# Rework of the MoE expert loop: SwiGLU product before the transpose, four-way column split of the down projection and scatter-back, a bf16 slot broadcast, and a new order of weight-stream slots

A Trainium2 kernel in Tile, reviewed for correctness before it was run.

## The reference

~~~python
import jax, jax.numpy as jnp
from jax import lax
import numpy as np
D_MODEL = 1024
BATCH = 1
SEQ = 256
DEPTH = 2
N_MIXERS = 2
CONV_WIDTH = 3
ATTN_GROUPS = ((128, 1), (512, 4), (2048, 16))
N_GROUPS = len(ATTN_GROUPS)
HEADS_PER_GROUP = 5
HEAD_DIM = 64
ATTN_WIDTH = N_GROUPS * HEADS_PER_GROUP * HEAD_DIM
ROPE_THETA = 10000.0
D_FF = 2816
N_EXPERTS = 8
TOP_K = 2
D_FF_EXPERT = 2816
RMS_EPS = 1e-6
N_EVEN = (DEPTH + 1) // 2
N_ODD = DEPTH // 2
kernel_name = "hybrid_conv_dilated_attn_moe_adaln"
def rms_norm(x, g):
    xf = x.astype(jnp.float32)
    y = xf * lax.rsqrt(jnp.mean(xf * xf, axis=-1, keepdims=True) + RMS_EPS)
    return (y * g.astype(jnp.float32)).astype(x.dtype)
def ada_params(c, w, b):
    mod = jax.nn.silu(c) @ w + b
    shift, scale, gate = jnp.split(mod, 3, axis=-1)
    return shift[:, None, :], scale[:, None, :], gate[:, None, :]
def modulated_residual(x, c, g, w_mod, b_mod, fn):
    shift, scale, gate = ada_params(c, w_mod, b_mod)
    h = rms_norm(x, g) * (1 + scale) + shift
    return x + gate * fn(h)
def rope(x, positions):
    inv_freq = ROPE_THETA ** (-jnp.arange(0, HEAD_DIM, 2, dtype=jnp.float32) / HEAD_DIM)
    ang = positions.astype(jnp.float32)[..., None] * inv_freq
    cos, sin = jnp.cos(ang)[:, :, None, :], jnp.sin(ang)[:, :, None, :]
    xf = x.astype(jnp.float32)
    x1, x2 = jnp.split(xf, 2, axis=-1)
    return jnp.concatenate([x1 * cos - x2 * sin, x2 * cos + x1 * sin], axis=-1).astype(x.dtype)
def short_conv_mixer(h, w_in, conv_w, w_out):
    b_gate, c_gate, u = jnp.split(h @ w_in, 3, axis=-1)
    v = c_gate * u
    conv = lax.conv_general_dilated(
        v, conv_w.astype(v.dtype)[:, None, :], window_strides=(1,),
        padding=[(CONV_WIDTH - 1, 0)], dimension_numbers=('NWC', 'WIO', 'NWC'),
        feature_group_count=v.shape[-1])
    return (b_gate * conv) @ w_out
def dilated_group_attention(q, k, v, dilation, steps):
    b, s, nh, dh = q.shape
    chunk = dilation * steps
    sp = -(-s // chunk) * chunk
    nb = sp // chunk
    pad = [(0, 0), (0, sp - s), (0, 0), (0, 0)]
    def to_blocks(t):
        return jnp.pad(t, pad).reshape(b, nb, steps, dilation, nh, dh)
    def with_prev(t):
        prev = jnp.pad(t[:, :-1], [(0, 0), (1, 0), (0, 0), (0, 0), (0, 0), (0, 0)])
        return jnp.concatenate([prev, t], axis=2)
    qb = to_blocks(q)
    kk = with_prev(to_blocks(k))
    vv = with_prev(to_blocks(v))
    scores = jnp.einsum('bnqrhd,bnkrhd->bnrhqk', qb, kk,
                        preferred_element_type=jnp.float32) * (dh ** -0.5)
    a = jnp.arange(steps)[:, None]
    j = jnp.arange(2 * steps)[None, :]
    band = (j >= a) & (j <= a + steps)
    not_first = jnp.arange(nb)[:, None, None] > 0
    valid = band[None] & (not_first | (j >= steps)[None])
    scores = jnp.where(valid[None, :, None, None], scores, -jnp.inf)
    lse = jax.nn.logsumexp(scores, axis=-1)
    p = jnp.exp(scores - lse[..., None])
    o = jnp.einsum('bnrhqk,bnkrhd->bnqrhd', p.astype(v.dtype), vv)
    o = o.reshape(b, sp, nh, dh)[:, :s]
    lse = lse.transpose(0, 1, 4, 2, 3).reshape(b, sp, nh)[:, :s]
    return o, lse
def dilated_attention_mixer(h, positions, w_qkv, w_o):
    b, s, _ = h.shape
    nh = N_GROUPS * HEADS_PER_GROUP
    qkv = (h @ w_qkv).reshape(b, s, 3, nh, HEAD_DIM)
    q = rope(qkv[:, :, 0], positions).reshape(b, s, N_GROUPS, HEADS_PER_GROUP, HEAD_DIM)
    k = rope(qkv[:, :, 1], positions).reshape(b, s, N_GROUPS, HEADS_PER_GROUP, HEAD_DIM)
    v = qkv[:, :, 2].reshape(b, s, N_GROUPS, HEADS_PER_GROUP, HEAD_DIM)
    outs, lses = [], []
    for g, (window, dil) in enumerate(ATTN_GROUPS):
        o, l = dilated_group_attention(q[:, :, g], k[:, :, g], v[:, :, g], dil, window // dil)
        outs.append(o)
        lses.append(l)
    alpha = jax.nn.softmax(jnp.stack(lses, axis=2), axis=2)
    o = jnp.stack(outs, axis=2) * alpha[..., None].astype(h.dtype)
    return o.reshape(b, s, ATTN_WIDTH) @ w_o
def swiglu(h, w_gate, w_up, w_down):
    return (jax.nn.silu(h @ w_gate) * (h @ w_up)) @ w_down
def moe_swiglu(h, w_router, w_gate, w_up, w_down):
    logits = jnp.einsum('bsd,de->bse', h, w_router, preferred_element_type=jnp.float32)
    top_val, top_idx = lax.top_k(logits, TOP_K)
    top_w = jax.nn.softmax(top_val, axis=-1)
    gates = jnp.sum(jax.nn.one_hot(top_idx, N_EXPERTS, dtype=jnp.float32) * top_w[..., None],
                    axis=-2).astype(h.dtype)
    out = jnp.zeros_like(h)
    for e in range(N_EXPERTS):
        out = out + gates[..., e:e + 1] * swiglu(h, w_gate[e], w_up[e], w_down[e])
    return out
def setup_inputs(seed: int = 0) -> dict:
    key = jax.random.key(seed)
    ks = jax.random.split(key, 20)
    D, F, FE, E = D_MODEL, D_FF, D_FF_EXPERT, N_EXPERTS
    def w(k, shape, fan_in, scale=1.0):
        return jax.random.normal(k, shape, jnp.float32) * (scale * fan_in ** -0.5)
    offsets = jax.random.randint(ks[2], (BATCH, 1), 0, 1024, dtype=jnp.int32)
    return {
        "x": jax.random.normal(ks[0], (BATCH, SEQ, D), jnp.float32),
        "c": jax.random.normal(ks[1], (BATCH, D), jnp.float32),
        "positions": offsets + jnp.arange(SEQ, dtype=jnp.int32)[None, :],
        "mod_w": w(ks[3], (DEPTH, 2, D, 3 * D), D, 0.5),
        "mod_b": 0.02 * jax.random.normal(ks[4], (DEPTH, 2, 3 * D), jnp.float32),
        "norm_g": 1.0 + 0.05 * jax.random.normal(ks[5], (DEPTH, 2, D), jnp.float32),
        "conv_w_in": w(ks[6], (N_EVEN, D, 3 * D), D),
        "conv_w": w(ks[7], (N_EVEN, CONV_WIDTH, D), CONV_WIDTH),
        "conv_w_out": w(ks[8], (N_EVEN, D, D), D),
        "ffn_w_gate": w(ks[9], (N_EVEN, D, F), D),
        "ffn_w_up": w(ks[10], (N_EVEN, D, F), D),
        "ffn_w_down": w(ks[11], (N_EVEN, F, D), F),
        "attn_w_qkv": w(ks[12], (N_ODD, D, 3 * ATTN_WIDTH), D),
        "attn_w_o": w(ks[13], (N_ODD, ATTN_WIDTH, D), ATTN_WIDTH),
        "router_w": w(ks[14], (N_ODD, D, E), D),
        "moe_w_gate": w(ks[15], (N_ODD, E, D, FE), D),
        "moe_w_up": w(ks[16], (N_ODD, E, D, FE), D),
        "moe_w_down": w(ks[17], (N_ODD, E, FE, D), FE),
        "final_g": 1.0 + 0.05 * jax.random.normal(ks[18], (D,), jnp.float32),
    }
def reference(x, c, positions, mod_w, mod_b, norm_g, conv_w_in, conv_w, conv_w_out,
              ffn_w_gate, ffn_w_up, ffn_w_down, attn_w_qkv, attn_w_o, router_w,
              moe_w_gate, moe_w_up, moe_w_down, final_g):
    c = c.astype(x.dtype)
    for i in range(DEPTH):
        j = i // N_MIXERS
        if i % N_MIXERS == 0:
            mixer = lambda h, j=j: short_conv_mixer(h, conv_w_in[j], conv_w[j], conv_w_out[j])
            channel = lambda h, j=j: swiglu(h, ffn_w_gate[j], ffn_w_up[j], ffn_w_down[j])
        else:
            mixer = lambda h, j=j: dilated_attention_mixer(h, positions, attn_w_qkv[j], attn_w_o[j])
            channel = lambda h, j=j: moe_swiglu(h, router_w[j], moe_w_gate[j], moe_w_up[j],
                                                moe_w_down[j])
        x = modulated_residual(x, c, norm_g[i, 0], mod_w[i, 0], mod_b[i, 0], mixer)
        x = modulated_residual(x, c, norm_g[i, 1], mod_w[i, 1], mod_b[i, 1], channel)
    return rms_norm(x, final_g)
_drawn_inputs = setup_inputs
def setup_inputs(seed=0):
    import zlib
    import numpy as np
    out = dict(_drawn_inputs(seed))
    spreads = {}
    factors = {}
    for name, (base, spread) in spreads.items():
        noise = np.random.default_rng([zlib.crc32(name.encode()), seed]).standard_normal(out[name].shape)
        drawn = base * np.exp(spread * noise) if base else spread * noise
        out[name] = __import__('jax').numpy.asarray(drawn.astype(out[name].dtype))
    for name, factor in factors.items():
        out[name] = (out[name] * factor).astype(out[name].dtype)
    return out
~~~

## The kernel before

This version passed the check below.

Parts that the change does not touch are left out, as marked.

~~~python
from collections import deque
from contextlib import ExitStack
import numpy as np
import concourse.bass as bass
import concourse.tile as tile
from concourse import mybir
from concourse._compat import with_exitstack
F32 = mybir.dt.float32
F32R = mybir.dt.float32r
BF16 = mybir.dt.bfloat16
I32 = mybir.dt.int32
AF = mybir.ActivationFunctionType
OP = mybir.AluOpType
AX = mybir.AxisListType
P = 128
D = 1024
S = 256
NT = S // P
KT = D // P
FF = 2816
NE = 8
NH = 15
HPG = 5
HD = 64
AW = NH * HD
EPS = 1e-6
PIECES = [(c, min(512, FF - c)) for c in range(0, FF, 512)]
LAST = [(0, 512, [(k, min(4, 22 - k)) for k in range(0, 22, 4)]),
        (512, 256, [(0, 8), (8, 8), (16, 6)]),
        (768, 256, [(0, 8), (8, 8), (16, 6)])]
ROUNDS = [(0, 1024), (1024, 1024), (2048, 768)]
DOWN = [(0, 1, 2), (3, 4, 5), (6, 7, 8), (9, 10)]
MAGIC = 12582912.0
BIG = 1.0e30
N_RAW = 5
N_SPLIT = 3
# ... lines 37 to 41 left out
def trunk_kernel(ctx: ExitStack, tc: tile.TileContext, a, out):
    nc = tc.nc
    ve, sc, pe, gp = nc.vector, nc.scalar, nc.tensor, nc.gpsimd
    cst = ctx.enter_context(tc.tile_pool(name="cst", bufs=1))
    pers = ctx.enter_context(tc.tile_pool(name="pers", bufs=1))
    ring = ctx.enter_context(tc.tile_pool(name="ring", bufs=2 * N_SPLIT))
    psum = ctx.enter_context(tc.tile_pool(name="psum", bufs=1, space=bass.MemoryType.PSUM))
# ... lines 49 to 51 left out
    def mm_tile():
        return psum.tile([P, 1024], F32, name="mm", tag="mm", bufs=3)
    def tp_tile():
        return psum.tile([P, 512], F32, name="tp", tag="tp", bufs=2)
    def mm(o, l, r, start, stop):
        pe.matmul(o, l, r, start=start, stop=stop, skip_group_check=True)
    conv = ExitStack()
    early = conv.enter_context(tc.tile_pool(name="conv", bufs=1))
    cin = cst.tile([P, KT], F32, name="cin")
    nc.sync.dma_start(cin, a["c"].rearrange("b (p k) -> (b p) k", p=P))
    x = pers.tile([P, NT, D], F32, name="x")
    x_in = a["x"].rearrange("b (i p) d -> p (b i) d", p=P)
    tab = pers.tile([P, 1024], F32, name="tables")
# ... lines 65 to 69 left out
    dif = cst.tile([P, P], F32, name="dif")
    gp.iota(dif, pattern=[[1, P]], base=0, channel_multiplier=-1, allow_small_or_imprecise_dtypes=True)
    ones = cst.tile([P, P], F32, name="ones")
    gp.memset(ones, 1.0)
    eps = cst.tile([P, 1], F32, name="eps")
    gp.memset(eps, 4 * EPS)
    ident = cst.tile([P, P], F32, name="ident")
    ve.tensor_scalar(ident, dif, 0.0, None, op0=OP.is_equal)
    csil = cst.tile([P, KT], F32, name="csil")
    sc.activation(csil, cin, AF.Silu)
    cb = early.tile([P, KT, 32], F32, name="cb")
    ve.tensor_copy(cb, csil[:, :, None].to_broadcast([P, KT, 32]))
    pick = [early.tile([P, P], F32, name=f"pick{n}") for n in range(2)]
# ... lines 83 to 86 left out
    warm = cst.tile([P, 1], F32, name="warm")
    sc.activation(warm, eps, AF.Sqrt)
    class Unit:
        def __init__(self, half):
            self.half = half
            self.tiles = []
        def at(self, c0, cw, n=P):
            h, c0 = divmod(c0, self.half)
            assert c0 + cw <= self.half
            return tuple(t[:n, c0:c0 + cw] for t in self.tiles[h])
    class RawUnit:
        tiles = ()
        def __init__(self, raw, pad, slot):
            self.raw, self.pad, self.slot = raw, pad, slot
        def at(self, k, c0, cw):
            return part_of(self.raw, P, k * self.pad + c0, k * self.pad + c0 + cw)
    def part_of(raw, n, c0, c1):
# ... lines 104 to 107 left out
    class Stream:
        def __init__(self):
# ... lines 110 to 113 left out
            for n in range(N_RAW):
                self.add_slot(f"raw{n}", lambda n=n: ring.tile([P, 2048], F32, name="raw", tag=f"raw{n}", bufs=1))
            self.late = deque()
            self.loaded = deque()
            self.wait = False
        def add_slot(self, tag, make, once=False):
            self.slots.append((tag, make, once))
        def add_w(self, load, half, parts):
# ... lines 122 to 143 left out
        def step(self, lo=True):
# ... lines 145 to 164 left out
            for n, c0, c1 in parts:
                hi = ring.tile([P, 1024], F32R, name="whi", tag="whi")
                lo_ = ring.tile([P, 1024], F32R, name="wlo", tag="wlo")
# ... lines 168 to 170 left out
                self.late.append(lambda lo_=lo_[:n, :c1 - c0], src=src, hi=hi[:n, :c1 - c0]:
                                 ve.tensor_sub(lo_, src, f32(hi)))
            if lo and not self.wait:
                self.finish()
        def finish(self, most=99):
# ... lines 176 to 184 left out
        def room(self):
# ... lines 186 to 191 left out
            return n + sum(len(u.tiles) for q in (self.ready, self.held) for u in q if not callable(u)) <= 2 * N_SPLIT
        def topup(self, most=99):
            n = len(self.ready)
            while self.room() and len(self.ready) - n < most:
# ... lines 196 to 212 left out
    st = Stream()
    def add_unit(w, k0, nk, c0, cw, apart=False):
        n = nk * cw
        half = 1024 // cw if n > 1024 else nk
# ... lines 217 to 224 left out
    class Mod:
# ... lines 226 to 229 left out
        def start_pe(self, pool, cols, dma=gp):
            self.acc = pool.tile([P, 512], F32, name="macc", bufs=2)
# ... lines 232 to 252 left out
        def start_ab(self):
            self.acc_ab = pers.tile([P, 2, 2, 512], F32, name="acc_ab")
# ... lines 255 to 257 left out
        def start_rows(self, dma=gp):
            self.A, self.B = (lambda t: (t[:, 0], t[:, 1]))(pers.tile([P, 2, D], F32, name="rows"))
            dma.dma_start(self.A[0:1], a["norm_g"][self.l, self.j].rearrange("(o n) -> o n", o=1))
            self.gb = pers.tile([P, D], F32, name="gb")
            gp.partition_broadcast(self.gb, self.A[0:1], channels=P)
        def start_g(self):
            self.acc_g = pers.tile([P, D], F32, name="acc_g")
# ... lines 265 to 298 left out
        def rows_g(self, hs=(0, 1), tile=tp_tile):
            if hs[0] == 0:
                self.G = pers.tile([P, D], F32, name="rowG")
# ... lines 302 to 321 left out
    COLS = (D, 2 * D, 0)
# ... lines 323 to 340 left out
    def swiglu_units(wg, wu):
# ... lines 342 to 346 left out
        return us
    def ffn_order(us):
        return [us[0], us[2], us[1], us[3]] + us[4:]
    def down_units(wd):
# ... lines 351 to 361 left out
    QKV = [(AW, 512), (AW + 512, 448), (0, 512), (512, 448), (2 * AW, 512), (2 * AW + 512, 448)]
# ... lines 363 to 395 left out
    def square_sum(i, h):
        if h == 0:
            ss[i] = pers.tile([P, 2], F32, name="ss", bufs=4)
        scr = pers.tile([P, 512], F32, name="scr", tag="rtmp", bufs=3)
        sc.activation(scr, x[:, i, h * 512:h * 512 + 512], AF.Square, accum_out=ss[i][:, h:h + 1])
    def rstd_of(i, meanwhile=None):
        v = pers.tile([P, 1], F32, name="var", bufs=2)
        ve.tensor_scalar(v, ss[i][:, 0:1], ss[i][:, 1:2], 1.0 / D, op0=OP.add, op1=OP.mult)
        r = pers.tile([P, 1], F32, name="rms", bufs=2)
# ... lines 405 to 409 left out
        t = pers.tile([P, 1], F32, name="nwt", bufs=2)
        ve.scalar_tensor_tensor(t, r, v, r, op0=OP.mult, op1=OP.mult)
        y = pers.tile([P, 1], F32, name="rstd", bufs=4)
        ve.scalar_tensor_tensor(y, t, 3.0, r, op0=OP.add, op1=OP.mult)
        return y
    def modulated(i, rstd, mod, hs, h=None):
        if h is None:
            h = pers.tile([P, D], F32, name="h", tag="h", bufs=2)
# ... lines 418 to 420 left out
        return h
    def split_to(hi, lo, src):
        sc.activation(hi, src, AF.Copy)
        ve.tensor_sub(lo, src, f32(hi))
# ... lines 425 to 429 left out
    def new_hT():
        return (pers.tile([P, KT, S], F32R, name="hTh"), pers.tile([P, KT, S], F32R, name="hTl"))
    def residual(i, h, po, mod, squares=True):
        c = slice(h * 512, h * 512 + 512)
        tmp = pers.tile([P, 512], F32, name="rtmp", tag="rtmp", bufs=3)
# ... lines 435 to 438 left out
    def wide(po, u, xT, k0, nk, cw, first, last, then=None):
# ... lines 440 to 442 left out
        for kk, f, p in steps:
# ... lines 444 to 447 left out
            mm(o, w, xT[p == 1][:, k0 + kk], first and (kk, p) == (0, 0) and f % 2 == 0,
               last and (kk, p) == (nk - 1, 2))
    def rows(po, u, xs, first, last, cols=(0, 512)):
        n = len(xs)
        for kk, (xh, xl) in enumerate(xs):
            r = xh.shape[0]
            for c0 in cols:
# ... lines 455 to 458 left out
                mm(o, xl, wh, False, last and kk == n - 1)
    def out_proj(n_units, act, after, mid, tail=N_SPLIT, start=None, each=lambda q: None, between=None):
        first, second, both = mm_tile(), mm_tile(), mm_tile()
        po = [[both[:, :512], first[:, :512]], [second[:, :512], both[:, 512:]]]
# ... lines 463 to 498 left out
    def make_angles():
# ... lines 500 to 503 left out
        tmp = pers.tile([P, 7, n], F32, name="angle_p", tag="rtmp", bufs=3)
        rnd = pers.tile([P, 7, n], F32, name="angle_r", tag="rtmp", bufs=3)
        two = pers.tile([P, 2, n], F32, name="angle_h", tag="rtmp", bufs=3)
# ... lines 507 to 521 left out
        yield
        turn, quarter = hi, lo
        ve.tensor_reduce(turn, tmp.rearrange("p k n -> p n k"), axis=AX.X, op=OP.add)
        whole(t2, turn)
        ve.tensor_sub(turn, turn, t2)
        ve.tensor_scalar(quarter, turn, 0.25, None, op0=OP.add)
        whole(t2, quarter)
        ve.tensor_sub(quarter, quarter, t2)
# ... lines 530 to 535 left out
    def make_masks():
        for i in range(NT):
            n = (i + 1) * P
            tmp = pers.tile([P, 2, n], I32, name="mdif", tag="rtmp", bufs=3)
            di, dm = tmp[:, 0], tmp[:, 1]
            gp.iota(di, pattern=[[-1, n]], base=i * P, channel_multiplier=1)
            tmp = pers.tile([P, 4, n], F32, name="mask", tag="h", bufs=2)
            ge, mk = tmp[:, 0], tmp[:, 1:4]
            ve.tensor_scalar(ge, di, 0.0, None, op0=OP.is_ge)
            ve.scalar_tensor_tensor(mk[:, 0], di, float(P), ge, op0=OP.is_le, op1=OP.mult)
            yield
            for g, m in ((2, 3), (1, 15)):
                ve.tensor_scalar(dm, di, m, None, op0=OP.bitwise_and)
                ve.scalar_tensor_tensor(mk[:, g], dm, 0.0, ge, op0=OP.is_equal, op1=OP.mult)
            ve.tensor_scalar(masks[i], mk, -1.0, -BIG, op0=OP.add, op1=OP.mult)
            yield
    rw = cst.tile([P, KT, NE], F32, name="rw")
    col_a = cst.tile([P, KT], F32, name="col_a")
    shift = cst.tile([P, NE], F32, name="shift")
    tri = cst.tile([P, NE, NE], F32, name="tri")
    upper = cst.tile([P, P], BF16, name="upper")
    ones_b = cst.tile([P, P], BF16, name="ones_b")
    slotc = cst.tile([P, 4], F32, name="slotc")
    slot = None
    def make_routing():
        nonlocal slot
        part = cst.tile([P, 4], I32, name="part")
        gp.iota(part, pattern=[[0, 4]], base=0, channel_multiplier=1)
        ve.tensor_scalar(part, part, 31, None, op0=OP.bitwise_and)
        partf = cst.tile([P, 4], F32, name="partf")
        ve.tensor_copy(partf, part)
        gp.iota(slotc, pattern=[[32, 4]], base=1, channel_multiplier=0, allow_small_or_imprecise_dtypes=True)
        ve.tensor_add(slotc, slotc, partf)
        nc.sync.dma_start(rw, a["router_w"][0].rearrange("(k p) e -> p k e", p=P))
        gp.iota(tri, pattern=[[1, NE], [-1, NE]], base=0, channel_multiplier=0, allow_small_or_imprecise_dtypes=True)
        ve.tensor_scalar(tri, tri, 0.0, None, op0=OP.is_gt)
        ve.tensor_scalar(upper, dif, 0.0, None, op0=OP.is_gt)
        ve.memset(ones_b, 1.0)
        slot = cst.tile([P, P], F32, name="slot", tag="dif")
        gp.iota(slot, pattern=[[1, P]], base=1, channel_multiplier=0, allow_small_or_imprecise_dtypes=True)
    pool = early
    m0 = mods[0]
    for q in range(4):
        st.step()
        if q == 0:
            m0.start_pe(pool, (0, D), nc.sync)
# ... lines 582 to 587 left out
    h0 = [pers.tile([P, D], F32, name="h", tag="h", bufs=2)]
    def rows_and_product():
        m0.rows_ab(0)
        ve.scalar_tensor_tensor(h0[0][:, :512], x[:, 0, :512], rs[0], m0.A[:, :512], op0=OP.mult, op1=OP.mult)
    for i in range(NT):
        for h in range(2):
            square_sum(i, h)
        rs.append(rstd_of(i, (lambda: None, rows_and_product)[i]))
    m0.start_pe(pool, (512, D + 512))
    hT = new_hT()
    st.step(lo=False)
    ve.tensor_add(h0[0][:, :512], h0[0][:, :512], m0.B[:, :512])
    h0.append(modulated(1, rs[1], m0, (0,)))
    for i in range(NT):
        transposed(h0[i], i, 0, hT)
    st.finish()
    st.step(lo=False)
    nc.sync.dma_start(cw_rows, a["conv_w"][0].rearrange("w (j p) -> (w j) p", p=P))
    nc.sync.dma_start(pos_i, a["positions"].rearrange("b (i p) -> p (b i)", p=P))
    nc.sync.dma_start(inv_f, a["inv_freq"])
    zT = (pool.tile([P, KT, S], F32R, name="zh"), pool.tile([P, KT, S], F32R, name="zl"))
    def conv_uc(cp, up):
        cs = pool.tile([P, 4, S], F32, name="cs", tag="cz")
        sc.activation(cs, cp.rearrange("p (f t) -> p f t", f=4), AF.Copy)
        v = pool.tile([P, 4, S + 2], F32, name="v")
# ... lines 613 to 615 left out
    def conv_sum(pc, v):
        t = pool.tile([P, 4, S], F32, name="tap")
# ... lines 618 to 624 left out
    def conv_b(pc, bp, t):
        z = pool.tile([P, 4, S], F32, name="z", tag="cz")
# ... lines 627 to 700 left out
    with tc.tile_pool(name="ffn", bufs=1) as pool:
        acts = (pool.tile([P, FF // P, S], F32R, name="ah"), pool.tile([P, FF // P, S], F32R, name="al"))
# ... lines 703 to 706 left out
        for n, (c0, cw) in enumerate(PIECES):
# ... lines 708 to 723 left out
            sg = pers.tile([P, 1024], F32, name="sgh", tag="h", bufs=2)
# ... lines 725 to 764 left out
    pool = attn.enter_context(tc.tile_pool(name="attn", bufs=1))
    kT = pool.tile([P, 8, S], F32, name="kT")
    qT = pool.tile([P, 8, S], F32, name="qT")
    vv = pool.tile([P, NT, AW], F32, name="vv")
    oT = None
    pend = deque()
    def rope_post(po, i, cw, dst, b0):
        nh = cw // HD
        src = po[:, :cw].rearrange("p (h d) -> p h d", d=HD)
        r = pool.tile([P, 512], F32, name="rope", bufs=3)
        sign = -1.0 if dst is qT else 1.0
        r2 = pool.tile([P, 512], F32, name="rope2")
# ... lines 777 to 804 left out
    def scores(it):
# ... lines 806 to 811 left out
        s = pool.tile([P, 3, S], F32, name="s", bufs=3)
        mx = pool.tile([P, 1], F32, name="mx", bufs=3)
        den = pool.tile([P, 1], F32, name="den", bufs=3)
# ... lines 815 to 834 left out
    def probs_out(it):
        n = it[1] + 1
        pt = pers.tile([P, 6, P], F32, name="pt", tag="h", bufs=2)
# ... lines 838 to 859 left out
    for n, (c0, cw) in enumerate(QKV):
# ... lines 861 to 867 left out
        if n == 3:
            sc.activation(warm, eps, AF.Exp)
        def part(i, kh, u, by_pass=(), last=True, po=pos, cw=cw):
            steps = [(kk, p) for kk in range(4) for p in range(3)]
            if by_pass:
# ... lines 873 to 918 left out
    def router_scale(q):
# ... lines 920 to 924 left out
        bT.append(pool.tile([P, 4, P], F32, name="bT", tag="rope", bufs=3))
# ... lines 926 to 933 left out
    N = len(its)
    oT = new_hT()
    def turn(n):
# ... lines 937 to 951 left out
        if n == 11:
            st.topup()
        if n == 10:
            st.add_slot("acc_ab", lambda: pers.tile([P, 2048], F32, name="raw", tag="acc_ab"))
# ... lines 956 to 963 left out
    def attn_act(q, i):
        r = []
        for k in (2 * q, 2 * q + 1):
            m = P if k < 7 else HD
            r.append((oT[0][:m, k, i * P:(i + 1) * P], oT[1][:m, k, i * P:(i + 1) * P]))
        return r
    moe = hT32 = lg = pairs = sel = gates = px = None
    def attention_end():
        nonlocal moe, hT32, lg, pairs, sel, gates, px
        turn(N + 2)
        attn.close()
        moe = ctx.enter_context(tc.tile_pool(name="moe", bufs=1))
        st.add_slot("early0", lambda: moe.tile([P, 2048], F32, name="early0", tag="acts"), once=True)
        st.add_slot("early1", lambda: moe.tile([P, 2048], F32, name="early1", tag="og"), once=True)
        st.add_slot("tables", lambda: [pers.tile([P, 1024], F32, name="rawt", tag="tables"),
                                       moe.tile([P, 1024], F32, name="rawm")])
        hT32 = moe.tile([P, KT, S], F32, name="hT32", tag="rawx")
        lg = moe.tile([P, NT, NE], F32, name="lg")
        pairs = moe.tile([P, NT, 2, NE, NE], F32, name="pairs", tag="xg")
        sel = moe.tile([P, NT, NE], BF16, name="sel")
        gates = moe.tile([P, NT, NE], F32, name="gates")
        px = moe.tile([P, NT, NE], F32, name="px")
    def router(i, q, lp):
        for k in range(4 * q, 4 * q + 4):
            mm(lp[:, :NE], hT32[:, k, i * P:(i + 1) * P], rw[:, k], k == 0, k == KT - 1)
    def for_router(i, q):
        p = tp_tile().rearrange("p (k t) -> p k t", k=4)
        for k in range(4):
            pe.transpose(p[:, k], x[:, i, (4 * q + k) * P:(4 * q + k + 1) * P], ident)
        sc.activation(hT32[:, 4 * q:4 * q + 4, i * P:(i + 1) * P], p, AF.Copy)
    def choose(i, lp):
        ve.scalar_tensor_tensor(lg[:, i], lp[:, :NE], rs[i], shift, op0=OP.mult, op1=OP.add)
        l = lg[:, i]
        gt, eq = pairs[:, i, 0], pairs[:, i, 1]
        other = l[:, None, :].to_broadcast([P, NE, NE])
        own = l[:, :, None].to_broadcast([P, NE, NE])
        ve.tensor_tensor(eq, other, own, op=OP.is_equal)
        ve.tensor_tensor(gt, other, own, op=OP.is_gt)
        ve.tensor_mul(eq, eq, tri)
        ve.tensor_add(gt, gt, eq)
        rank = moe.tile([P, NE], F32, name="rank", bufs=2)
        ve.tensor_reduce(rank, gt, axis=AX.X, op=OP.add)
        ve.tensor_scalar(sel[:, i], rank, 1.5, None, op0=OP.is_lt)
    def place():
        pp = tp_tile()
        for i in range(NT):
            o = pp[:, i * NE:(i + 1) * NE]
            mm(o, upper, sel[:, i], i == 0, i == 0)
            for b in range(i):
                mm(o, ones_b, sel[:, b], False, b == i - 1)
        for i in range(NT):
            ve.scalar_tensor_tensor(px[:, i], pp[:, i * NE:(i + 1) * NE], 1.0, sel[:, i], op0=OP.add, op1=OP.mult)
    def weigh(i):
        mx = moe.tile([P, 1], F32, name="rmx", bufs=2)
        ve.tensor_reduce(mx, lg[:, i], axis=AX.X, op=OP.max, negate=True)
        ex = moe.tile([P, NE], F32, name="rex", bufs=2)
        sc.activation(ex, lg[:, i], AF.Exp, bias=mx)
        den = moe.tile([P, 1], F32, name="rden", bufs=2)
        ve.scalar_tensor_tensor(gates[:, i], ex, 1.0, sel[:, i], op0=OP.mult, op1=OP.mult, accum_out=den)
        ve.reciprocal(den, den)
        ve.tensor_scalar(gates[:, i], gates[:, i], den, None, op0=OP.mult)
    xg, Gs, GTs = {}, {}, {}
    def one_hot(pr):
        G = pers.tile([P, NT, 2, P], F32R, name="G", tag="gb")
        for i in range(NT):
            for b in range(2):
                e = 2 * pr + b
                ve.tensor_scalar(G[:, i, b], slot, px[:, i, e:e + 1], None, op0=OP.is_equal)
        Gs[pr] = G
    sums_of = rest = turn_of = None
    def turn_tile():
        turn_of.rotate()
        return turn_of[0]
    def gather(pr, ks, which, p):
        G = Gs[pr]
        for n, k in enumerate(ks):
            o = p[:, n * S:(n + 1) * S]
            for w in which:
                for i in range(NT):
                    mm(o, (hh, hl)[w][:, i, k * P:(k + 1) * P], G[:, i].rearrange("p b n -> p (b n)"),
                       w == 0 and i == 0 and n % 2 == 0, w == 1 and i == NT - 1)
    def gathered(pr, ks, p, copy):
        if pr not in xg:
            xg[pr] = moe.tile([P, KT, S], F32, name="xg", tag="xg")
        copy(xg[pr][:, ks[0]:ks[-1] + 1].rearrange("p k t -> p (k t)"), p[:, :len(ks) * S])
    def act_copy(o, i):
        sc.activation(o, i, AF.Copy)
    def spread(e):
        pxb = pers.tile([P, NT, P], F32, name="pxb", tag="rtmp", bufs=3)
        ve.tensor_copy(pxb, px[:, :, e:e + 1].to_broadcast([P, NT, P]))
        p = turn_tile()
        for i in range(NT):
            mm(p[:, i * P:(i + 1) * P], pxb[:, i], ident, i == 0, i == NT - 1)
        GT = moe.tile([P, 4, S], F32, name="GT")
        for g in range(4):
            ve.tensor_scalar(GT[:, g], p[:, :S], slotc[:, g:g + 1], None, op0=OP.is_equal)
        GTs[e] = GT
    def overflow():
        wg, wu, wd = a["moe_w_gate"][0], a["moe_w_up"][0], a["moe_w_down"][0]
        ov = moe.tile([P, FF], F32, name="ov", tag="acts")
        hs = ov[:, 2048:2560]
        wts = deque(pers.tile([P, 512], F32, name="ovw", tag="rtmp", bufs=3) for _ in range(2))
        gov = moe.tile([P, NT, NE], F32, name="gov")
        po, pg = sums_of
        for i in range(NT):
            ve.scalar_tensor_tensor(gov[:, i], px[:, i], P + 0.5, gates[:, i], op0=OP.is_gt, op1=OP.mult)
        for i in range(NT):
            hTo = ov[:, :D].rearrange("p (k t) -> p k t", t=P)
            for q in range(2):
                c = slice(q * 512, q * 512 + 512)
                ve.tensor_add(hs, f32(hh[:, i, c]), f32(hl[:, i, c]))
                p = turn_tile().rearrange("p (k t) -> p k t", k=4)
                for k in range(4):
                    pe.transpose(p[:, k], hs[:, k * P:(k + 1) * P], ident)
                sc.activation(hTo[:, 4 * q:4 * q + 4], p, AF.Copy)
            for e in range(NE):
                for f0 in range(0, FF, 256):
                    for n, w in enumerate((wg, wu)):
                        for k in range(0, KT, 2):
                            wts.rotate()
                            wt = wts[0].rearrange("p (k n) -> p k n", k=2)
                            gp.dma_start(wt, w[e, k * P:(k + 2) * P, f0:f0 + 256].rearrange("(k p) n -> p k n", p=P))
                            for kk in range(2):
                                mm(pg[:, n * 512:n * 512 + 256], hTo[:, k + kk], wt[:, kk], k + kk == 0, k + kk == KT - 1)
                    sg = ov[:, D:D + 256]
                    sc.activation(sg, pg[:, :256], AF.Silu)
                    ve.tensor_mul(sg, sg, pg[:, 512:768])
                    p = turn_tile()
                    for f in range(2):
                        pe.transpose(p[:, f * P:(f + 1) * P], sg[:, f * P:(f + 1) * P], ident)
# ... lines 1094 to 1109 left out
    def after(i, h, po):
# ... lines 1111 to 1113 left out
        elif (i, h) == (1, 1):
            hh = pers.tile([P, NT, D], F32R, name="hh", tag="hTh")
            hl = pers.tile([P, NT, D], F32R, name="hl", tag="hTl")
# ... lines 1117 to 1120 left out
        if i == 1:
            if h == 0:
                nxt[1] = pers.tile([P, D], F32, name="h", tag="h", bufs=2)
            c = slice(h * 512, h * 512 + 512)
            ve.tensor_mul(nxt[1][:, c], x[:, 1, c], A[:, c])
    def shifted(i, h):
        c = slice(h * 512, h * 512 + 512)
        ve.scalar_tensor_tensor(nxt[i][:, c], nxt[i][:, c], rs[i], B[:, c], op0=OP.mult, op1=OP.add)
    def round_h(i, h):
        c = slice(h * 512, h * 512 + 512)
        sc.activation(hh[:, i, c], nxt[i][:, c], AF.Copy)
    def remainder_h(i, h):
        c = slice(h * 512, h * 512 + 512)
        ve.tensor_sub(hl[:, i, c], nxt[i][:, c], f32(hh[:, i, c]))
    def mid(h, n):
        if (h, n) == (0, 2):
            for_router(0, 0)
        elif (h, n) == (1, 1):
            lps[0] = tp_tile()
            for q in range(2):
                router(0, q, lps[0])
        elif (h, n) == (1, 2):
            nxt[0] = pers.tile([P, D], F32, name="h", tag="h", bufs=2)
            ve.scalar_tensor_tensor(nxt[0], x[:, 0], rs[0], A, op0=OP.mult, op1=OP.mult)
            choose(0, lps[0])
            ve.tensor_add(nxt[0], nxt[0], B)
            for_router(1, 0)
            st.add_slot("rows", lambda: pers.tile([P, 2048], F32, name="raw", tag="rows"))
            st.step(lo=False)
    A, B = mods[3].A, mods[3].B
    def each(q):
        for _ in range(2):
            st.step()
    out_proj(4, attn_act, after, mid, each=each, between=attention_end)
    lp = tp_tile()
    router(1, 0, lp)
    for_router(1, 1)
    router(1, 1, lp)
    st.add_slot("rawx", lambda: moe.tile([P, 2048], F32, name="rawx", tag="rawx"))
    for n in range(2 * N_SPLIT):
        st.add_slot(f"ring{n}", lambda: [ring.tile([P, 1024], F32, name="rawr", tag=t) for t in ("whi", "wlo")])
    rs[1] = rstd_of(1, lambda: remainder_h(0, 0))
    round_h(0, 1)
    choose(1, lp)
    mods[3].rows_g((0,), mm_tile)
# ... lines 1166 to 1169 left out
    one_hot(0)
    remainder_h(1, 0)
    shifted(1, 1)
    round_h(1, 1)
    most = moe.tile([P, 1], F32, name="most")
    over = moe.tile([P, 1], I32, name="over")
    counts = moe.tile([P, NE], I32, name="counts")
    cnt = tp_tile()
    for i in range(NT):
        mm(cnt[:, :NE], ones_b, sel[:, i], i == 0, i == NT - 1)
    sums_of = deque(mm_tile() for _ in range(2))
    rest = mm_tile()
    turn_of = deque(tp_tile() for _ in range(2))
    ps = [rest, sums_of[0]]
    for q in range(2):
        gather(0, range(4 * q, 4 * q + 4), (0,), ps[q])
    remainder_h(0, 1)
    remainder_h(1, 1)
    ve.tensor_copy(counts, cnt[:, :NE])
    for q in range(2):
        gather(0, range(4 * q, 4 * q + 4), (1,), ps[q])
        gathered(0, range(4 * q, 4 * q + 4), ps[q], (act_copy, ve.tensor_copy)[q])
    st.add_slot("h", lambda: [pers.tile([P, 1024], F32, name="rawh", tag="h", bufs=2) for _ in range(2)])
    ve.tensor_reduce(most, cnt[:, :NE], axis=AX.X, op=OP.max)
    ve.tensor_scalar(over, most, P + 0.5, None, op0=OP.is_gt)
    G2 = pers.tile([P, 512], F32, name="G2", tag="acc_g")
    for h in range(2):
        r = slice(64 * h, 64 * h + 64)
        sc.activation(G2[r], mods[3].G[r, 512 * h:512 * h + 512], AF.Copy)
    fg = acts = og = n_of = None
    trans = None
    sums = moe.tile([P, NT, len(LAST)], F32, name="sums")
    def by_groups(n, fn):
        with tc.If(n > 64):
            fn(2)
            with tc.If(n > 96):
                fn(3)
    def turned(g, ss, p, nb):
        for m in range(nb):
            pe.transpose(p[:, m * P:(m + 1) * P], ss[g][:, m * P:(m + 1) * P], ident)
    def activated(g, p, r, nb):
        v = p.rearrange("p (m c) -> p m c", c=P)[:, :nb]
        sil = moe.tile([P, 4, 64], F32, name="sil", bufs=2)
        sc.activation(sil[:, :nb], v[:, :, 0:64], AF.Silu)
        ve.tensor_mul(acts[:, 8 * r:8 * r + 2 * nb, 32 * g:32 * g + 32].rearrange("p (j m) t -> p m j t", j=2),
                      sil[:, :nb].rearrange("p m (j t) -> p m j t", j=2),
                      v[:, :, 64:128].rearrange("p m (j t) -> p m j t", j=2))
    def block(n, pieces, use, between=lambda n: None):
        nonlocal trans, acts
        us = []
        late = []
        for n_, (m, some) in enumerate(pieces):
            us.append([st.get() for _ in range(m)])
            for g in range(2):
                use(g, some, us[-1])
            if n_ == 0 and trans is not None:
                r, nb, ss = trans
                if r == 0:
                    assert not any(u.slot[0] == "early0" for q in (st.ready, st.held) for u in q)
                    acts = moe.tile([P, FF // P, P], F32, name="acts")
                for g in range(2):
                    p = turn_tile()
                    turned(g, ss, p, nb)
                    activated(g, p, r, nb)
                late = [turn_tile() for _ in range(2)]
            between(n_)
        def more(g):
            if late:
                turned(g, ss, late[g - 2], nb)
            for (_, some), u in zip(pieces, us):
                use(g, some, u)
        by_groups(n, more)
        if late:
            for g in (2, 3):
                activated(g, late[g - 2], r, nb)
            trans = None
        for u in us:
            for _ in u:
                st.done()
    def groups():
        sums_of.rotate()
        bk = [sums_of[0], rest]
        return [bk[g // 2][:, g % 2 * 512:g % 2 * 512 + 512] for g in range(4)]
    def back(e, i, n):
        ps = [turn_tile(), turn_tile()]
        GT = GTs[e]
        def part(g):
            for h in range(2):
                r = slice(64 * h, 64 * h + 64)
                mm(ps[h], GT[r, g, i * P:(i + 1) * P], og[r, g], g == 0, g == 3)
        for g in range(2):
            part(g)
        by_groups(n, part)
        for h in range(2):
            c = slice(512 * h, 512 * h + 512)
            ve.scalar_tensor_tensor(x[:, i, c], ps[h], gates[:, i, e:e + 1], x[:, i, c], op0=OP.mult, op1=OP.add)
    for e in range(NE):
        pr, b = divmod(e, 2)
        n_before, n_of = n_of, nc.values_load(counts[0:1, e:e + 1], engines=[mybir.EngineType.PE], min_val=0, max_val=S)
        if e == 1:
            engines = [mybir.EngineType.PE, mybir.EngineType.Activation, mybir.EngineType.DVE, mybir.EngineType.Pool]
            flag = nc.values_load(over[0:1, 0:1], engines=engines, min_val=0, max_val=1)
            with tc.If(flag > 0):
                overflow()
        if e == NE - 2:
            fg = pers.tile([P, D], F32, name="fg", tag="gb")
            gp.dma_start(fg[0:1], a["final_g"].rearrange("(o n) -> o n", o=1))
            gp.partition_broadcast(fg, fg[0:1], channels=P)
        for r, (c0, cw) in enumerate(ROUNDS):
            bank = groups()
            N = cw // 2
            def use(g, k0, us):
                for kk in range(2):
                    k = k0 + kk
                    for j in range(4):
                        mm(bank[g][32 * j:32 * j + 32, :N], xg[pr][:, k, b * P + 32 * g:b * P + 32 * g + 32],
                           us[j // 2].at(kk, j % 2 * N, N), k == 0, k == KT - 1)
            for h in range(2):
                block(n_of, [(2, 4 * h + 2 * q) for q in range(2)], use)
                if r == 0 and e > 0:
                    back(e - 1, h, n_before)
                if (e, r, h) == (0, 0, 0):
                    for i in range(NT):
                        weigh(i)
            ss = []
            for g in range(4):
                ss.append(pers.tile([P, 512], F32, name="gu", tag="rtmp", bufs=3))
                sc.activation(ss[g][:, :N], bank[g][:, :N], AF.Copy)
            trans = r, N // P, ss
        if b == 1 and e < NE - 1:
            one_hot(pr + 1)
        if e == NE - 1:
            break
        bank = groups()
        def use(g, q, us):
            for j in range(4):
                c, f = divmod(j, 2)
                mm(bank[g][32 * j:32 * j + 32], acts[:, 2 * q + f, 32 * g:32 * g + 32], us[0].at(f, 512 * c, 512),
                   q == 0, q == FF // 256 - 1)
        for m, qs in enumerate(DOWN):
            block(n_of, [(1, q) for q in qs], use)
            if m == 0:
                spread(e)
            elif b == 1 and m < 3:
                for q in range(2 * m - 2, 2 * m):
                    p = turn_tile()
                    gather(pr + 1, (2 * q, 2 * q + 1), (0, 1), p)
                    gathered(pr + 1, (2 * q, 2 * q + 1), p, act_copy)
        og = moe.tile([P, 4, 512], F32, name="og")
        for g in range(4):
            ve.tensor_mul(og[:, g], bank[g], G2)
    e = NE - 1
    cols = [slice(c0, c0 + cw) for c0, cw, _ in LAST]
    y = pers.tile([P, NT, D], F32, name="y", tag="hTh")
    def last_back(n, i):
        c = cols[n]
        cw = c.stop - c.start
        p = turn_tile()[:, :cw]
        def part(g):
            mm(p, GTs[e][:, g, i * P:(i + 1) * P], ogs[n][:, g], g == 0, g == 3)
        for g in range(2):
            part(g)
        by_groups(n_of, part)
        ve.scalar_tensor_tensor(x[:, i, c], p, gates[:, i, e:e + 1], x[:, i, c], op0=OP.mult, op1=OP.add)
        scr = pers.tile([P, 512], F32, name="scr", tag="rtmp", bufs=3)
        sc.activation(scr[:, :cw], x[:, i, c], AF.Square, accum_out=sums[:, i, n:n + 1])
        if n < 2:
            ve.tensor_mul(y[:, i, c], x[:, i, c], fg[:, c])
    ogs = []
    for n, (c0, cw, ks) in enumerate(LAST):
        bank = groups()
        def use(g, ks, us):
            for n_, k in enumerate(ks):
                j = 32 * (k % 4)
                mm(bank[g][j:j + 32, :cw], acts[:, k, 32 * g:32 * g + 32], us[0].at(n_, 0, cw), k < 4, k + 4 >= FF // P)
        pieces = [(1, range(k, k + nk)) for k, nk in ks]
        for m in range(0, len(ks), 3):
            def between(q):
                if n > 0 and q < 2:
                    last_back(n - 1, q)
            block(n_of, pieces[m:m + 3], use, between)
            if (n, m) == (0, 0):
                spread(e)
                sc.activation(warm, eps, AF.Sqrt)
        og = moe.tile([P, 4, cw], F32, name="og", tag="xg" if n == 1 else "og")
        for g in range(4):
            ve.tensor_mul(og[:, g], bank[g][:, :cw], mods[3].G[:, cols[n]])
        ogs.append(og)
    for i in range(NT):
        last_back(len(LAST) - 1, i)
    v = moe.tile([P, NT], F32, name="v")
    r = moe.tile([P, NT], F32, name="r")
    t = moe.tile([P, NT], F32, name="t")
    ve.tensor_reduce(v, sums, axis=AX.X, op=OP.add)
    sc.activation(r, v, AF.Sqrt, bias=eps, scale=4.0 / D)
    ve.tensor_scalar(v, v, -4.0 / D, -4 * EPS, op0=OP.mult, op1=OP.add)
    ve.reciprocal(r, r)
    ve.tensor_mul(t, r, v)
    ve.tensor_mul(t, t, r)
    ve.scalar_tensor_tensor(r, t, 3.0, r, op0=OP.add, op1=OP.mult)
    last = cols[-1].start
    for i in range(NT):
        sc.activation(y[:, i, :last], y[:, i, :last], AF.Copy, scale=r[:, i:i + 1])
        ve.scalar_tensor_tensor(y[:, i, last:], x[:, i, last:], r[:, i:i + 1], fg[:, last:], op0=OP.mult, op1=OP.mult)
    to = out.rearrange("b (i p) d -> p (b i) d", p=P)
    for i in range(NT):
        nc.sync.dma_start(to[:, i, last:], y[:, i, last:])
        nc.sync.dma_start(to[:, i, :last], y[:, i, :last])
_INS = ["x", "c", "positions", "mod_w", "mod_b", "norm_g", "conv_w_in", "conv_w", "conv_w_out", "ffn_w_gate",
        "ffn_w_up", "ffn_w_down", "attn_w_qkv", "attn_w_o", "router_w", "moe_w_gate", "moe_w_up", "moe_w_down",
        "final_g"]
def build(arrays):
    import concourse.bacc as bacc
    nc = bacc.Bacc("TRN2", target_bir_lowering=False, num_devices=1)
    args = {}
    for name, arr in arrays.items():
        args[name] = nc.dram_tensor(f"in_{name}_dram", arr.shape, mybir.dt.from_np(arr.dtype),
                                    kind="ExternalInput").ap()
    out = nc.dram_tensor("out_0_dram", (1, S, D), F32, kind="ExternalOutput").ap()
# ... lines 1389 to 1400 left out
~~~

## The change

The gate and up sums of two 32-token groups are multiplied while still token-major and packed into one 128-partition tile, so one set of transposes serves two groups and only plain copies follow. The down projection accumulates both ff tiles in one PSUM quadrant per 256-column chunk. `back` then handles both token tiles at once with four K=32 row tiles in four banks. The position broadcast runs in bf16 and moves earlier in the expert. The freed SBUF becomes further weight-stream slots, topped up as soon as they are available.

~~~diff
--- before.py
+++ after.py
@@ -554,8 +554,9 @@
     shift = cst.tile([P, NE], F32, name="shift")
     tri = cst.tile([P, NE, NE], F32, name="tri")
     upper = cst.tile([P, P], BF16, name="upper")
     ones_b = cst.tile([P, P], BF16, name="ones_b")
+    ident_b = cst.tile([P, P], BF16, name="ident_b")
     slotc = cst.tile([P, 4], F32, name="slotc")
     slot = None
     def make_routing():
         nonlocal slot
@@ -570,8 +571,9 @@
         gp.iota(tri, pattern=[[1, NE], [-1, NE]], base=0, channel_multiplier=0, allow_small_or_imprecise_dtypes=True)
         ve.tensor_scalar(tri, tri, 0.0, None, op0=OP.is_gt)
         ve.tensor_scalar(upper, dif, 0.0, None, op0=OP.is_gt)
         ve.memset(ones_b, 1.0)
+        ve.tensor_copy(ident_b, ident)
         slot = cst.tile([P, P], F32, name="slot", tag="dif")
         gp.iota(slot, pattern=[[1, P]], base=1, channel_multiplier=0, allow_small_or_imprecise_dtypes=True)
     pool = early
     m0 = mods[0]
@@ -973,9 +975,8 @@
         turn(N + 2)
         attn.close()
         moe = ctx.enter_context(tc.tile_pool(name="moe", bufs=1))
         st.add_slot("early0", lambda: moe.tile([P, 2048], F32, name="early0", tag="acts"), once=True)
-        st.add_slot("early1", lambda: moe.tile([P, 2048], F32, name="early1", tag="og"), once=True)
         st.add_slot("tables", lambda: [pers.tile([P, 1024], F32, name="rawt", tag="tables"),
                                        moe.tile([P, 1024], F32, name="rawm")])
         hT32 = moe.tile([P, KT, S], F32, name="hT32", tag="rawx")
         lg = moe.tile([P, NT, NE], F32, name="lg")
@@ -1048,13 +1049,11 @@
         copy(xg[pr][:, ks[0]:ks[-1] + 1].rearrange("p k t -> p (k t)"), p[:, :len(ks) * S])
     def act_copy(o, i):
         sc.activation(o, i, AF.Copy)
     def spread(e):
-        pxb = pers.tile([P, NT, P], F32, name="pxb", tag="rtmp", bufs=3)
-        ve.tensor_copy(pxb, px[:, :, e:e + 1].to_broadcast([P, NT, P]))
         p = turn_tile()
         for i in range(NT):
-            mm(p[:, i * P:(i + 1) * P], pxb[:, i], ident, i == 0, i == NT - 1)
+            mm(p[:, i * P:(i + 1) * P], pxb[:, i], ident_b, i == 0, i == NT - 1)
         GT = moe.tile([P, 4, S], F32, name="GT")
         for g in range(4):
             ve.tensor_scalar(GT[:, g], p[:, :S], slotc[:, g:g + 1], None, op0=OP.is_equal)
         GTs[e] = GT
@@ -1144,22 +1143,23 @@
             ve.scalar_tensor_tensor(nxt[0], x[:, 0], rs[0], A, op0=OP.mult, op1=OP.mult)
             choose(0, lps[0])
             ve.tensor_add(nxt[0], nxt[0], B)
             for_router(1, 0)
-            st.add_slot("rows", lambda: pers.tile([P, 2048], F32, name="raw", tag="rows"))
-            st.step(lo=False)
+            st.topup()
     A, B = mods[3].A, mods[3].B
     def each(q):
         for _ in range(2):
-            st.step()
+            if st.slots:
+                st.step()
     out_proj(4, attn_act, after, mid, each=each, between=attention_end)
     lp = tp_tile()
     router(1, 0, lp)
     for_router(1, 1)
     router(1, 1, lp)
     st.add_slot("rawx", lambda: moe.tile([P, 2048], F32, name="rawx", tag="rawx"))
     for n in range(2 * N_SPLIT):
         st.add_slot(f"ring{n}", lambda: [ring.tile([P, 1024], F32, name="rawr", tag=t) for t in ("whi", "wlo")])
+    st.topup()
     rs[1] = rstd_of(1, lambda: remainder_h(0, 0))
     round_h(0, 1)
     choose(1, lp)
     mods[3].rows_g((0,), mm_tile)
@@ -1169,8 +1169,12 @@
     mods[3].rows_g((1,), mm_tile)
     one_hot(0)
     remainder_h(1, 0)
     shifted(1, 1)
+    st.add_slot("rows", lambda: pers.tile([P, 2048], F32, name="raw", tag="rows"))
+    st.add_slot("acc_g", lambda: [pers.tile([P, 1024], F32, name="rawa", tag="acc_g"),
+                                  moe.tile([P, 1024], F32, name="rawg")])
+    st.topup()
     round_h(1, 1)
     most = moe.tile([P, 1], F32, name="most")
     over = moe.tile([P, 1], I32, name="over")
     counts = moe.tile([P, NE], I32, name="counts")
@@ -1191,83 +1195,87 @@
         gathered(0, range(4 * q, 4 * q + 4), ps[q], (act_copy, ve.tensor_copy)[q])
     st.add_slot("h", lambda: [pers.tile([P, 1024], F32, name="rawh", tag="h", bufs=2) for _ in range(2)])
     ve.tensor_reduce(most, cnt[:, :NE], axis=AX.X, op=OP.max)
     ve.tensor_scalar(over, most, P + 0.5, None, op0=OP.is_gt)
-    G2 = pers.tile([P, 512], F32, name="G2", tag="acc_g")
-    for h in range(2):
-        r = slice(64 * h, 64 * h + 64)
-        sc.activation(G2[r], mods[3].G[r, 512 * h:512 * h + 512], AF.Copy)
-    fg = acts = og = n_of = None
+    G4 = moe.tile([P, 256], F32, name="G4")
+    for c in range(4):
+        r = slice(32 * c, 32 * c + 32)
+        sc.activation(G4[r], mods[3].G[r, 256 * c:256 * c + 256], AF.Copy)
+    fg = acts = og = n_of = pxb = None
     trans = None
     sums = moe.tile([P, NT, len(LAST)], F32, name="sums")
     def by_groups(n, fn):
         with tc.If(n > 64):
             fn(2)
             with tc.If(n > 96):
                 fn(3)
-    def turned(g, ss, p, nb):
+    def multiplied(a, bank, N):
+        for g in range(2):
+            sc.activation(a[64:, :N], bank[g][:64, :N], AF.Silu)
+            ve.tensor_mul(a[64 * g:64 * g + 64, :N], a[64:, :N], bank[g][64:, :N])
+    def turned(a, p, nb):
         for m in range(nb):
-            pe.transpose(p[:, m * P:(m + 1) * P], ss[g][:, m * P:(m + 1) * P], ident)
-    def activated(g, p, r, nb):
-        v = p.rearrange("p (m c) -> p m c", c=P)[:, :nb]
-        sil = moe.tile([P, 4, 64], F32, name="sil", bufs=2)
-        sc.activation(sil[:, :nb], v[:, :, 0:64], AF.Silu)
-        ve.tensor_mul(acts[:, 8 * r:8 * r + 2 * nb, 32 * g:32 * g + 32].rearrange("p (j m) t -> p m j t", j=2),
-                      sil[:, :nb].rearrange("p m (j t) -> p m j t", j=2),
-                      v[:, :, 64:128].rearrange("p m (j t) -> p m j t", j=2))
+            pe.transpose(p[:, m * P:(m + 1) * P], a[:, m * P:(m + 1) * P], ident)
+    def activated(h, p, r, nb):
+        v = p.rearrange("p (m g j t) -> p m g j t", g=2, j=2, t=32)[:, :nb]
+        for n, copy in enumerate((act_copy, ve.tensor_copy)):
+            g = 64 * h + 32 * n
+            copy(acts[:, 8 * r:8 * r + 2 * nb, g:g + 32].rearrange("p (j m) t -> p m j t", j=2), v[:, :, n])
     def block(n, pieces, use, between=lambda n: None):
         nonlocal trans, acts
         us = []
-        late = []
+        late = None
         for n_, (m, some) in enumerate(pieces):
             us.append([st.get() for _ in range(m)])
             for g in range(2):
                 use(g, some, us[-1])
             if n_ == 0 and trans is not None:
-                r, nb, ss = trans
+                r, nb, a_s = trans
                 if r == 0:
                     assert not any(u.slot[0] == "early0" for q in (st.ready, st.held) for u in q)
                     acts = moe.tile([P, FF // P, P], F32, name="acts")
-                for g in range(2):
-                    p = turn_tile()
-                    turned(g, ss, p, nb)
-                    activated(g, p, r, nb)
-                late = [turn_tile() for _ in range(2)]
+                p = turn_tile()
+                turned(a_s[0], p, nb)
+                activated(0, p, r, nb)
+                late = turn_tile()
             between(n_)
         def more(g):
-            if late:
-                turned(g, ss, late[g - 2], nb)
+            if late is not None and g == 2:
+                turned(a_s[1], late, nb)
             for (_, some), u in zip(pieces, us):
                 use(g, some, u)
         by_groups(n, more)
-        if late:
-            for g in (2, 3):
-                activated(g, late[g - 2], r, nb)
+        if late is not None:
+            activated(1, late, r, nb)
             trans = None
         for u in us:
             for _ in u:
                 st.done()
     def groups():
         sums_of.rotate()
         bk = [sums_of[0], rest]
         return [bk[g // 2][:, g % 2 * 512:g % 2 * 512 + 512] for g in range(4)]
-    def back(e, i, n):
-        ps = [turn_tile(), turn_tile()]
+    def back(e, n):
+        ps = [sums_of[1][:, :512], sums_of[1][:, 512:], turn_tile(), turn_tile()]
         GT = GTs[e]
         def part(g):
-            for h in range(2):
-                r = slice(64 * h, 64 * h + 64)
-                mm(ps[h], GT[r, g, i * P:(i + 1) * P], og[r, g], g == 0, g == 3)
+            for i in range(NT):
+                for c in range(4):
+                    r = slice(32 * c, 32 * c + 32)
+                    mm(ps[c][:, 256 * i:256 * i + 256], GT[r, g, i * P:(i + 1) * P], og[r, g], g == 0 and i == 0,
+                       g == 3 and i == NT - 1)
         for g in range(2):
             part(g)
         by_groups(n, part)
-        for h in range(2):
-            c = slice(512 * h, 512 * h + 512)
-            ve.scalar_tensor_tensor(x[:, i, c], ps[h], gates[:, i, e:e + 1], x[:, i, c], op0=OP.mult, op1=OP.add)
+        for i in range(NT):
+            for c in range(4):
+                cs = slice(256 * c, 256 * c + 256)
+                ve.scalar_tensor_tensor(x[:, i, cs], ps[c][:, 256 * i:256 * i + 256], gates[:, i, e:e + 1], x[:, i, cs],
+                                        op0=OP.mult, op1=OP.add)
     for e in range(NE):
         pr, b = divmod(e, 2)
         n_before, n_of = n_of, nc.values_load(counts[0:1, e:e + 1], engines=[mybir.EngineType.PE], min_val=0, max_val=S)
-        if e == 1:
+        if e == NE - 2:
             engines = [mybir.EngineType.PE, mybir.EngineType.Activation, mybir.EngineType.DVE, mybir.EngineType.Pool]
             flag = nc.values_load(over[0:1, 0:1], engines=engines, min_val=0, max_val=1)
             with tc.If(flag > 0):
                 overflow()
@@ -1285,40 +1293,42 @@
                         mm(bank[g][32 * j:32 * j + 32, :N], xg[pr][:, k, b * P + 32 * g:b * P + 32 * g + 32],
                            us[j // 2].at(kk, j % 2 * N, N), k == 0, k == KT - 1)
             for h in range(2):
                 block(n_of, [(2, 4 * h + 2 * q) for q in range(2)], use)
-                if r == 0 and e > 0:
-                    back(e - 1, h, n_before)
+                if (r, h) == (0, 0) and e > 0:
+                    back(e - 1, n_before)
+                elif (r, h) == (1, 1):
+                    pxb = moe.tile([P, NT, P], BF16, name="pxb")
+                    ve.tensor_copy(pxb, px[:, :, e:e + 1].to_broadcast([P, NT, P]))
+                elif (r, h) == (2, 0):
+                    spread(e)
                 if (e, r, h) == (0, 0, 0):
                     for i in range(NT):
                         weigh(i)
-            ss = []
-            for g in range(4):
-                ss.append(pers.tile([P, 512], F32, name="gu", tag="rtmp", bufs=3))
-                sc.activation(ss[g][:, :N], bank[g][:, :N], AF.Copy)
-            trans = r, N // P, ss
+            a_s = [pers.tile([P, 512], F32, name="gu", tag="rtmp", bufs=3) for _ in range(2)]
+            for n in range(2):
+                multiplied(a_s[n], bank[2 * n:2 * n + 2], N)
+            trans = r, N // P, a_s
         if b == 1 and e < NE - 1:
             one_hot(pr + 1)
         if e == NE - 1:
             break
         bank = groups()
         def use(g, q, us):
-            for j in range(4):
-                c, f = divmod(j, 2)
-                mm(bank[g][32 * j:32 * j + 32], acts[:, 2 * q + f, 32 * g:32 * g + 32], us[0].at(f, 512 * c, 512),
-                   q == 0, q == FF // 256 - 1)
+            for f in range(2):
+                for c in range(4):
+                    mm(bank[g][32 * c:32 * c + 32, :256], acts[:, 2 * q + f, 32 * g:32 * g + 32],
+                       us[0].at(f, 256 * c, 256), (q, f) == (0, 0), (q, f) == (FF // 256 - 1, 1))
         for m, qs in enumerate(DOWN):
             block(n_of, [(1, q) for q in qs], use)
-            if m == 0:
-                spread(e)
-            elif b == 1 and m < 3:
+            if b == 1 and 0 < m < 3:
                 for q in range(2 * m - 2, 2 * m):
                     p = turn_tile()
                     gather(pr + 1, (2 * q, 2 * q + 1), (0, 1), p)
                     gathered(pr + 1, (2 * q, 2 * q + 1), p, act_copy)
-        og = moe.tile([P, 4, 512], F32, name="og")
+        og = moe.tile([P, 4, 256], F32, name="og")
         for g in range(4):
-            ve.tensor_mul(og[:, g], bank[g], G2)
+            ve.tensor_mul(og[:, g], bank[g][:, :256], G4)
     e = NE - 1
     cols = [slice(c0, c0 + cw) for c0, cw, _ in LAST]
     y = pers.tile([P, NT, D], F32, name="y", tag="hTh")
     def last_back(n, i):
@@ -1348,11 +1358,10 @@
                 if n > 0 and q < 2:
                     last_back(n - 1, q)
             block(n_of, pieces[m:m + 3], use, between)
             if (n, m) == (0, 0):
-                spread(e)
                 sc.activation(warm, eps, AF.Sqrt)
-        og = moe.tile([P, 4, cw], F32, name="og", tag="xg" if n == 1 else "og")
+        og = moe.tile([P, 4, cw], F32, name="og", tag="og" if n == 1 else "xg")
         for g in range(4):
             ve.tensor_mul(og[:, g], bank[g][:, :cw], mods[3].G[:, cols[n]])
         ogs.append(og)
     for i in range(NT):
~~~

## The check

The check is the build for the chip, then a run in the instruction-level simulator with its race detector on. The run must end, and the outputs must be finite and agree with the reference within bounds. The ways it can end:

A. it passes
B. a data race: two accesses to the same memory (SBUF, PSUM or DRAM) that nothing orders, a PSUM bank conflict among them
C. a semaphore race: a wait that different increments can meet, or an increment or clear that is not ordered with a wait and can change what the wait sees
D. deadlock or hang: instructions wait on each other for ever, whether the build finds the cycle, the simulator stops, or the run times out
E. NaN or inf turns up in an output or on the way
F. wrong values: finite, but they differ from the reference by more than the check allows
G. a read of memory that was never written or still holds another tile's data, or an access out of bounds
H. the build refuses the kernel: no space, an operand or instruction that the hardware rules do not allow, or a check of the builder such as low-precision accumulation
I. the chip stops the program with an error

## The review, before the run

**1. The turn tiles and `late` (least trusted).** `turn_of = deque(tp_tile() for _ in range(2))` gives T0 and T1, whose slots held earlier `tp` tiles such as `lp` and `cnt`.
- Nothing calls `turn_tile()` before e=0, r=1. The first gather uses `ps = [rest, sums_of[0]]`, `trans` is None through r=0, `back` needs `e > 0`, and `spread` comes at (2,0).
- At (r,h)=(1,0), `p = turn_tile()` yields T1, which `turned(a_s[0], p, nb)` fills (nb=4, all 512 columns).
- `late = turn_tile()` then yields T0. Its only writer is `turned(a_s[1], late, nb)` inside `more(2)`, under `tc.If(n > 64)` on PE.
- `activated(1, late, r, nb)` stands outside the If. ACT and DVE read all 512 columns of T0 whatever the count.
- If `counts[0] <= 64`, T0 has never been written, and its bytes still belong to an older `tp` tile.
- The old block had no such gap: groups 0 and 1 each filled a turn tile, so the two `late` tiles were those same tiles, already written.
- 256 tokens × top 2 over 8 experts average exactly 64 per expert. A shared logit shift spreads the counts further, so the skipped branch is about an even chance for expert 0.
- The stale numbers would be harmless, since `acts[:, :, 64:]` is consumed only when n > 64. The simulator, however, refuses such a read.
- At r=2 of e=0 the same order recurs: p=T1, late=T0.

**2. `rest` when groups 2 and 3 are skipped.** `multiplied` always reads `bank[2:4]`. The first gather writes all 1024 columns of `rest` on 128 partitions, so this is initialised and finite. A stale group 3 passes through the shared transpose as finite data and is not used.

**3. PSUM in `back`.** `ps` is four distinct banks: two in `sums_of[1]` and two turn tiles.
- `start` is set only at g=0, i=0. The i=1 columns then find clear bits and overwrite, as the Trainium skill's "PSUM — Partial Sum Buffer" page describes.
- Within one call of `back`, each row tile c writes only its own bank, so different row tiles do not share one there.
- `sums_of[1]` is the previous down bank, already read into `og`. The next `groups()` reuses it after the x updates, which Tile orders.

**4. Down projection.** Quadrant c of bank g accumulates 22 ff tiles. Start is `(q, f) == (0, 0)` and stop is (10,1). `G4` rows 32c hold gate columns 256c onward, matching `og` and the x slices. `slotc` repeats every 32 partitions, so K=32 slices of `GT` are valid.

**5. `multiplied` layout.** Silu goes to `a[64:]`. The g=0 product goes to `a[:64]`, and the g=1 product is in place. Tile orders the reuse of the upper half. The product has one SBUF input and one PSUM input, so the two-SBUF-input quadrant rule of the skill's "VectorE: DVE Perf Modes" page does not apply. The `(m g j t)` view maps to k = 8r + j·nb + m, as before.

**6. Lifetimes.** `GT` is rewritten at (2,0), after `back(e-1)` at (0,0). `pxb` is written at (1,1) and read at (2,0). `gu` takes two of three `rtmp` slots. In LAST, the 512-wide `og` goes to tag `xg` (8 KiB) after its last gather data is read, and tag `og` now stays at 4 KiB. `rows` and `acc_g` become stream slots after `shifted(1, 1)` and `rows_g((1,))`.

**7. Space.** Per partition: `og` −4 KiB, `sil` −2, `rawg` +4, `G4` +1, `pxb` +0.5, `ident_b` +0.25. The net is slightly negative in the MoE phase.

**8. Numerics.** Positions are integers up to 256, exact in bf16.

**9. Overflow at e=6.** `trans` is None there, `hh`/`hl` are alive until `y`, and the additions to x commute.

**10. Smaller doubts.** These are the hidden `topup` internals, the `early0` assertion (at most the seventh slot, and eight units are consumed in r=0), and operands starting at partition 96.

Chances: A 0.36, B 0.02, C 0.01, D 0.03, E 0.02, F 0.03, G 0.47, H 0.05, I 0.01.
Forecast: G.

## The result

The version read memory that it had not written, or went out of bounds.

~~~text
RuntimeError: Attempt to read data for psum tensor tp_4585 (id: 132) accessed memory that's potentially conflicting with
  - tp_4407 (line 55, id: 119)
  - tp_4579 (line 55, id: 128)
~~~

## The repair

A later version passed the same check. Against the failing version:

~~~diff
--- before.py
+++ after.py
@@ -1190,18 +1190,20 @@
     remainder_h(0, 1)
     remainder_h(1, 1)
     ve.tensor_copy(counts, cnt[:, :NE])
     for q in range(2):
         gather(0, range(4 * q, 4 * q + 4), (1,), ps[q])
         gathered(0, range(4 * q, 4 * q + 4), ps[q], (act_copy, ve.tensor_copy)[q])
     st.add_slot("h", lambda: [pers.tile([P, 1024], F32, name="rawh", tag="h", bufs=2) for _ in range(2)])
     ve.tensor_reduce(most, cnt[:, :NE], axis=AX.X, op=OP.max)
     ve.tensor_scalar(over, most, P + 0.5, None, op0=OP.is_gt)
+    for t in turn_of:
+        ve.memset(t, 0.0)
     G4 = moe.tile([P, 256], F32, name="G4")
     for c in range(4):
         r = slice(32 * c, 32 * c + 32)
         sc.activation(G4[r], mods[3].G[r, 256 * c:256 * c + 256], AF.Copy)
     fg = acts = og = n_of = pxb = None
     trans = None
     sums = moe.tile([P, NT, len(LAST)], F32, name="sums")
     def by_groups(n, fn):
         with tc.If(n > 64):
~~~

## Why

The fault is a PSUM tile whose only write before a certain read is conditional, while that read is not. In the failing `block`, one turn tile is filled straight away: `p = turn_tile()`, then `turned(a_s[0], p, nb)`. A second one is taken by `late = turn_tile()`. Before it is read, `block` writes it only in `more`, by `turned(a_s[1], late, nb)` when `g == 2`, and `more` runs through `by_groups`, under `tc.If(n > 64)`. The read stands outside: `if late is not None:` is a test at build time, and the `activated(1, late, r, nb)` that it builds executes whatever the count.

Call the two tiles of `turn_of = deque(tp_tile() for _ in range(2))` T0 and T1, in order of creation. The events for expert 0 are:

- Round 0 has `trans` as None, `back` needs `e > 0`, and the first gather uses `rest` and `sums_of[0]`. No turn tile is touched.
- In round 1 with h=0, the first rotation gives T1. Four transposes fill its 512 columns without any condition.
- The next rotation gives T0 as `late`. If `counts[0]` is at most 64, PE skips the branch and T0 has still never been written.
- `activated(1, late, r, nb)` then copies from T0, the even 64-column groups on ACT and the odd ones on DVE. Those bytes still belong to older `tp` tiles, and the simulator refuses the read.

The earlier version had the same unconditional read. It used two turn tiles for groups 0 and 1 first, so its two `late` tiles were the same two, already written. Merging two groups into one transpose removed that accidental initialisation of T0.

The message fits this. Between `cnt = tp_tile()` and T0 the code creates three tiles: two in `sums_of` and `rest`. T0 is therefore the fourth tile after `cnt`, and ids 128 and 132 differ by four. If ids count tiles in order of creation, tp_4579 is `cnt` and tp_4585 is T0. `cnt` writes only `cnt[:, :NE]`, 8 of 512 columns. If T0 took its slot, the other columns would belong to an older tile, which would explain the two conflicting names. This identification is an inference.

The repair adds `for t in turn_of:` with `ve.memset(t, 0.0)`, after the last read of `cnt`. Each turn tile now has an unconditional first write over all its columns, so the slot belongs to it before any branch. By the count above, the write to T0 is the one needed. T1's first use already filled it, and its memset is harmless.

The memset makes the read well defined; it does not change a value that matters. The copies land in `acts[:, :, 64:]`. Only groups 2 and 3 read those columns, and their matmuls run only when the count exceeds 64, in which case the transposes have overwritten the tile. The repair therefore corrects initialisation, and the copy in the untaken case remains wasted work.

`back`, `G4`, the bf16 `pxb` and the new stream slots are the same in the passing version, so they did not fail this check.

Not settled: the value of `counts[0]`, the failing instruction, and which tile tp_4407 is. The message gives none of them. A memset of T0 alone, or moving the last `activated` under the condition, was not run.

## On a chip

By the code, this fault would do no harm on a chip: leftover PSUM contents would be copied into `acts[:, :, 64:]`, which no executed matmul reads when the count is at most 64. The objection shown is the simulator's; no chip run is shown.

## The review in hindsight

The review named both the fault and the letter. The deciding step was following the rotation of `turn_of` from its creation: "`late = turn_tile()` then yields T0. Its only writer is `turned(a_s[1], late, nb)` inside `more(2)`". It set that against the unconditional `activated(1, late, r, nb)`.

It also asked why the earlier version was exempt, and found that "groups 0 and 1 each filled a turn tile". That explains how a change that reduced the transposes exposed an old read.

It judged correctly that the stale numbers are harmless and that only the read itself is refused. A zero fill as the whole repair agrees with that.

The open point was the run-time count of expert 0, which it put at about an even chance and could not read from the code. That is why 0.36 stayed on a pass, and reading the code without running the reference gives no sharper figure.

## What to carry to other kernels

When a tile is written under a run-time condition and read outside it, find an unconditional write to that same tile that comes first, covering every column read. Do this again whenever a change reduces how many tiles of a rotation are filled beforehand, because an earlier use may have been the only initialisation. That the values read are never used does not satisfy a checker that tracks who owns the bytes; here one fill of the tiles before the loop did. A fill settles initialisation alone, so check as well that what is read when the condition is false cannot reach a result.
